# A change to a kernel

A Trainium2 kernel in raw Bass. Each change is traced through the code before it is run; then its result is given, and at the end why.

## The inputs

From the reference program:

~~~python
D_MODEL = 1024
BATCH = 1
SEQ = 512
DEPTH = 1
CHUNK = 64
N_META = 16
EPS = 1e-6
POOL_GROUPS = 4
POOL_WINDOWS = (2, 4, 8, 16)
POOL_WIDTH = D_MODEL // 4
POOL_GDIM = POOL_WIDTH // POOL_GROUPS
CONV_WIDTH = D_MODEL // 4
CONV_KSIZE = 31
FOX_HEADS = 8
FOX_HEAD_DIM = 64
FOX_WIDTH = FOX_HEADS * FOX_HEAD_DIM
Q_BLOCK = 128
N_BRANCH = 3
IN_SPLITS = (POOL_WIDTH, CONV_WIDTH, CONV_WIDTH, FOX_WIDTH, FOX_WIDTH, FOX_WIDTH, FOX_HEADS, N_BRANCH * D_MODEL)
N_IN = sum(IN_SPLITS)
N_GROUPS = 4
EXPERTS_PER_GROUP = 4
N_EXPERTS = N_GROUPS * EXPERTS_PER_GROUP
TOP_K = 2
EXPERT_HIDDEN = D_MODEL // 4
DEPTH_2 = 2
HEAD_DIM = 64
N_HEADS = D_MODEL // HEAD_DIM
A_KV_HEADS = 4
CMP_BLOCK = 32
CMP_STRIDE = 16
CMP_HIDDEN = 256
SEL_BLOCK = 64
N_SELECT = 16
WINDOW_A = 512
QUERY_BLOCK = 128
B_KV_HEADS = 2
WINDOW_B = 128
N_A_LAYERS = max(1, DEPTH_2 // 2)
D_FF = 2816
CONV_WIDTH_2 = 3
ROPE_THETA = 10000.0
NEG = -1e30
FORCE = 1e6
A_IN_COLS = sum(A_SPLIT)
def setup_inputs(seed=0):
    out = dict(first_inputs(seed))
    for name, value in second_inputs(seed + 1).items():
        if name != "x":
            out[name + "_2"] = value
    return out
def setup_inputs(seed=0):
    import zlib
    import numpy as np
    out = dict(_drawn_inputs(seed))
    spreads = {}
    factors = {'pool_b': 4.098,
     'conv_b': 4.715,
     'conv_ln_g': 3.561,
     'conv_ln_b': 4.772,
     'router_g_b': 3.297,
     'router_e_b': 8.0,
     'norm_attn_2': 7.506,
     'norm_ffn_2': 2.764,
     'kv_norm_2': 8.0,
     'b_sinks_2': 20.997,
     'ffn_conv_b_2': 2.81,
     'final_norm_2': 8.075}
    for name, (base, spread) in spreads.items():
        noise = np.random.default_rng([zlib.crc32(name.encode()), seed]).standard_normal(out[name].shape)
        drawn = base * np.exp(spread * noise) if base else spread * noise
        out[name] = jnp.asarray(drawn.astype(out[name].dtype))
    for name, factor in factors.items():
        out[name] = (out[name] * factor).astype(out[name].dtype)
    return out
~~~

## The kernel

This version passes the check below. Parts that the changes do not touch are left out, as marked.

~~~python
from contextlib import ExitStack
import numpy as np
import concourse.bass as bass
from concourse import mybir
F32 = mybir.dt.float32
F32R = mybir.dt.float32r
ALU = mybir.AluOpType
ACT = mybir.ActivationFunctionType
AX = mybir.AxisListType.X
P = 128
D = 1024
C = D // P
# ... lines 13 to 15 left out
QT = SEQ // P
HD = 64
EPS = 1e-6
NEG = -1e30
KC = 8
UNIT = KC * P
# ... lines 22 to 24 left out
N_EXP, EXP_HID = 16, 256
# ... lines 26 to 31 left out
SCALE = HD ** -0.5
# ... lines 33 to 43 left out
SLOTS = 4
AHEAD = 3
PICKS = 2
PAIRED = PICKS * SEQ
TILES = PAIRED // P
# ... lines 49 to 55 stand in the diff
        ("prio", 4), ("eps", 1), ("one", 1), ("slot", TILES), ("bound", TILES - 1), ("expert", N_EXP - 1), ("cell", CELLS),
        ("token", QT), ("cvalid", QT), ("cpos", 2 * CMP_B // 2)]
V0 = {}
N_VEC = 0
for _name, _count in VECS:
    V0[_name] = N_VEC
# ... lines 62 to 65 left out
C0 = {}
N_CONST = 0
for _name, _count in CONSTS:
# ... lines 69 to 75 stand in the diff
R = {}
N_RES = 0
for _name, _count in STAGES:
    R[_name] = N_RES
# ... lines 80 to 92 left out
ITEMS = {"fox": FOX_ITEMS, "nsa0": NSA_ITEMS, "nsa1": NSA_ITEMS, "swa": SWA_ITEMS}
# ... lines 94 to 102 left out
for _name, _items in ITEMS.items():
    A0[_name], Q0[_name], O0[_name], M0[_name] = _a, _q, _o, _m
    _n = len(_items) * CHUNKS[_name]
    _a, _q, _m = _a + _n, _q + CHUNKS[_name], _m + _n * MASKS[_name]
# ... lines 107 to 113 stand in the diff
for _name, _count in ALONE:
    L0[_name] = N_ALONE
    N_ALONE += _count
X0 = {"n1": 0, "n2": C, "na0": 2 * C, "nf0": 3 * C, "na1": 4 * C, "kv": 5 * C, "nf_1": 6 * C}
HID0 = {"pool": 0, "conv": 2, "merge": 4, "ffn0": 12, "ffn1": 12 + FC}
SQ0 = {"n1": 0, "ln": C, "n2": C + 2, "nf1": 2 * C + 2, "nf0": 3 * C + 2, "na1": 4 * C + 2, "nf_1": 5 * C + 2, "nfin": 6 * C + 2}
# ... lines 120 to 125 stand in the diff
    return M_UNITS if c == CELLS - 1 else 6 * c + 10
def hidden_result(c):
    return R["cells"] + (2 * c - 1 if c else 0)
# ... lines 129 to 132 left out
def build(nc, stream, experts, x_in, vecs_in, consts_in, invcnt_in, iota_in, out):
    with ExitStack() as ctx:
        def sb(name, shape, dt=F32):
            return ctx.enter_context(nc.sbuf_tensor(name, shape, dt))
        def sem(name):
            return ctx.enter_context(nc.semaphore(name))
        arena_at = (nc.sbuf_base + 31) // 32 * 32
        sb("arena", [P, 2 * FC * SEQ])
        HIDH = nc.alloc_sbuf_tensor_at("hid_hi", [P, FC * SEQ], F32R, offset=arena_at)
        HIDL = nc.alloc_sbuf_tensor_at("hid_lo", [P, FC * SEQ], F32R, offset=arena_at + FC * SEQ * 4)
        SPARE = nc.alloc_sbuf_tensor_at("spare", [P, C * T1], F32, offset=arena_at)
        raw_at = (nc.sbuf_base + 31) // 32 * 32
        raw = sb("raw", [P, SLOTS, UNIT])
        w_lo = nc.alloc_sbuf_tensor_at("w_lo", [P, SLOTS, UNIT], F32R, offset=raw_at)
        w_hi = sb("w_hi", [P, SLOTS, UNIT], F32R)
        x_at = (nc.sbuf_base + 31) // 32 * 32
        XH = sb("x_hi", [P, C, T1], F32R)
        XL = sb("x_lo", [P, C, T1], F32R)
        H = sb("resid", [P, C, T1])
        ev_at = (nc.sbuf_base + 31) // 32 * 32
        EV = sb("staged", [P, EV_SLOTS, 2 + T1])
        ts_at = (nc.sbuf_base + 31) // 32 * 32
# ... lines 155 to 157 left out
        vecs = sb("vecs", [P, N_VEC])
        consts = sb("consts", [P, N_CONST])
        gate48 = sb("gate48", [P, QT, 3 * NH])
        route = sb("route", [P, 12, QT, 16])
        ones2 = sb("ones_r", [P, P], F32R)
        gain_sq = sb("gain_squares", [P, C])
        one_root = sb("one_root", [P, 1])
# ... lines 165 to 170 stand in the diff
        low = FC * SEQ - C * T1
        cursor = [o_bytes]
        def over(name, shape, dt=F32, at=None):
# ... lines 174 to 192 left out
        glu = over("glu", [P, 2, KS - 1 + T1])
        sig = over("sig", [P, 2, T1])
        inv = over("inv_count", [P, 2, T1])
# ... lines 196 to 217 stand in the diff
            size = 4
            for s in shape[1:]:
                size *= s
            small[0] += -(-size // 32) * 32
            assert small[0] <= arena_at + 88 * KB
            return placed(name, small[0] - -(-size // 32) * 32, shape, dt)
# ... lines 224 to 226 left out
        SOFAR = brief("marks_before", [P, QT + 1, N_EXP])
        PLACE = brief("places", [P, QT, N_EXP])
        CHOSEN = brief("chosen_places", [P, QT, N_EXP])
        SLOT_OF = brief("slots_of_picks", [P, PICKS, QT])
        COUNT = brief("counts", [P, 3, N_EXP])
        CROSS = brief("crossings", [P, N_EXP - 1, TILES - 1])
# ... lines 233 to 239 stand in the diff
        q2_at = cursor[0]
        Q2 = over("q2", [P, 8, SEQ])
        ks_at = cursor[0]
        KSEL = over("k_sel", [P, 2, SEQ])
        KWIN = over("k_win", [P, 2, SEQ])
        VSEL = over("v_sel", [P, QT, 2 * P])
        VWIN = over("v_win", [P, QT, 2 * P])
# ... lines 247 to 265 left out
        PS = ctx.enter_context(nc.psum_tensor("psum", [P, 8, 512], F32))
# ... lines 267 to 278 left out
        lin_done = sem("lin_done")
        lin_free = sem("lin_free")
# ... lines 281 to 286 left out
        silu_done = sem("silu_done")
# ... lines 288 to 296 left out
        dve_ready = sem("dve_ready")
# ... lines 298 to 313 left out
        m_loaded = [sem(f"m_loaded{s}") for s in range(M_SLOTS)]
        iota_loaded = sem("iota_loaded")
        mw_hi = sem("mw_hi")
        m_ready = sem("m_ready")
# ... lines 318 to 331 stand in the diff
        y_hi = sem("y_hi")
        y_lo = sem("y_lo")
        def const(name, width=None, rows=P, start=0):
# ... lines 335 to 339 left out
        def moe_slot(kind, s):
            base, more = {"raw": (raw, raw_more), "hi": (w_hi, w_hi_more), "lo": (w_lo, w_lo_more)}[kind]
            return base[:, s, :] if s < SLOTS else more[:, s - SLOTS, :]
        def pair(r):
            return PS[:, 2 * (r % PAIRS):2 * (r % PAIRS) + 2, :]
# ... lines 345 to 363 left out
        def number(kind, i, n, per=1, count=A0):
# ... lines 365 to 371 left out
        def queries(kind, n):
            half, t = ITEMS[kind][n][0:2]
            q0 = P * t if kind != "fox" else META + P * (t - 1) if t else 0
            return QSTAGE[:, half, q0:q0 + P]
        def keys_of(kind, i, n):
            half, t = ITEMS[kind][n][0:2]
# ... lines 378 to 396 left out
        def values(kind, i, n, width, j):
            half = ITEMS[kind][n][0]
# ... lines 399 to 420 left out
        def out_place(kind, i, n):
            half, t = ITEMS[kind][n][0:2]
# ... lines 423 to 439 left out
        def _(sp):
            sp.dma_start(vecs[:, :], vecs_in).then_inc(vecs_loaded, 16)
            sp.dma_start(consts[:, 0:2 * P], consts_in[:, 0:2 * P]).then_inc(ones_loaded, 16)
            for i in range(4):
                sp.dma_start(H[:, 2 * i:2 * i + 2, :], x_in[:, 2 * i:2 * i + 2, :]).then_inc(x_loaded[i], 16)
            for s in range(SLOTS):
                sp.dma_start(raw[:, s, :], stream[s, :, :]).then_inc(raw_loaded[s], 16)
            sp.dma_start(inv[:, :, :], invcnt_in).then_inc(inv_loaded, 16)
            sp.dma_start(consts[:, 2 * P:], consts_in[:, 2 * P:]).then_inc(consts_loaded, 16)
            first = U["kc"] // SLOTS
            with sp.Fori(1, first) as i:
                for s in range(SLOTS):
                    sp.wait_ge(unit_used, i * SLOTS + (s + 1 - SLOTS))
                    sp.dma_start(raw[:, s, :], stream[i * SLOTS + s, :, :]).then_inc(raw_loaded[s], 16)
            for m in range(M_HID):
# ... lines 455 to 461 stand in the diff
                for u in range(6):
                    m = 6 * c - 2 + u
                    if m >= M_SLOTS:
                        sp.wait_ge(m_used, m + 1 - M_SLOTS)
                    sp.dma_start(moe_slot("raw", m % M_SLOTS), experts[bass.ds((now if u < M_HID else before) + u, 1), :, :].rearrange("o p n -> p (o n)"))\
                      .then_inc(m_loaded[m % M_SLOTS], 16)
            for m in range(M_UNITS - M_OUT, M_UNITS):
# ... lines 469 to 475 stand in the diff
                    sp.wait_ge(unit_used, i * SLOTS + (s + 1 - SLOTS))
                    sp.dma_start(raw[:, s, :], stream[i * SLOTS + s, :, :]).then_inc(raw_loaded[s], 16)
            for n in range(N_UNITS // SLOTS * SLOTS, N_UNITS):
                sp.wait_ge(unit_used, n + 1 - SLOTS)
                sp.dma_start(raw[:, n % SLOTS, :], stream[n, :, :]).then_inc(raw_loaded[n % SLOTS], 16)
            for c in range(0, C, 2):
                sp.wait_ge(h_ready, C + c + 2)
                sp.dma_start(out[:, c:c + 2, :], H[:, c:c + 2, META:T1]).then_inc(stored, 16)
            sp.wait_ge(stored, 16 * C // 2)
        @block.gpsimd
        def _(pool):
# ... lines 487 to 492 left out
            pool.memset(route[:, :, :, :], 0.0).then_inc(pads_zeroed, 1)
            pool.wait_ge(lin_done, L0["gath"] + C)
            for k in range(TILES):
                pool.memset(Y[:, k, :], 0.0).then_inc(y_zeroed, 1)
            pool.wait_ge(lin_done, L0["scat"] + C)
            pool.memset(EV[:, :, 0:2], 0.0).then_inc(pads_zeroed, 1)
        @block.tensor
        def _(pe):
            def take_pair(r):
                if not isinstance(r, int) or r >= PAIRS:
                    pe.wait_ge(lin_free, r - (PAIRS - 1))
            def three(outs_, slot, k, moving, start, stop):
                for p, (wt, part) in enumerate(((w_hi, 0), (w_hi, 1), (w_lo, 0))):
                    for o, m in zip(outs_, moving):
                        last = pe.matmul(o, wt[:, slot, k * P:(k + 1) * P], m[part], start=start and p == 0, stop=stop and p == 2,
                                         skip_group_check=True)
# ... lines 509 to 515 left out
            def unit(n, slot, r, rslot, t, src, ready=None, chunks=range(KC), first=True, last=True, ends=True):
# ... lines 517 to 520 left out
                for j, k in enumerate(chunks):
                    if ready is not None:
                        pe.wait_ge(ready[0], ready[1] + (j + 1) * (ready[2] if len(ready) > 2 else 1))
                    hi, lo = src(j)
                    mm = three(out_of(rslot, t), slot, k, moving_of(hi, lo, t), first and j == 0, last and j == len(chunks) - 1)
                mm.then_inc(unit_used if ends else lin_done, 1)
            def two_units(n, r, t, src, ready):
# ... lines 528 to 530 left out
                for k in range(KC):
                    pe.wait_ge(ready[0], ready[1] + k + 1)
                    hi, lo = src(k)
# ... lines 534 to 539 left out
            def turn(r, source, t):
                take_pair(r)
                tiles = token_tiles1() if t == T1 else [(P * i, 0, P * i, P) for i in range(QT)]
# ... lines 543 to 583 left out
            def attention(kind, results):
                body, depth, lag = len(ITEMS[kind]), DEPTH[kind], LAG[kind]
                nsa, fox = kind in ("nsa0", "nsa1"), kind == "fox"
                def step(i, n):
# ... lines 588 to 624 left out
                    if exists(kind, i, n - lag - 1) and not (meta and exists(kind, i, n - lag)):
# ... lines 626 to 638 left out
                        tiles = len(key_tiles(kind, m))
# ... lines 640 to 726 left out
            pe.wait_ge(dve_ready, 6)
            attention("fox", R["ot1"])
            turn_outputs(R["ot1"], 4, OT1[:, 1:QT + 1, :], T2)
            with pe.Fori(0, 4) as i:
                for m in range(2):
# ... lines 732 to 734 left out
                    pe.wait_ge(hid_ready, HID0["merge"])
                    pe.wait_ge(ev_used, E0["merge"])
# ... lines 737 to 741 left out
            unit(n, n % SLOTS, r, r % PAIRS, T2, x_of(T2), (x_ready, X0["n2"]))
            gathered_sum("n2", T2)
            pe.wait_ge(scaled, 2)
# ... lines 745 to 757 stand in the diff
            pe.matmul(pair(r)[:, 0, 0:QT * N_EXP], const("before"), MARK[:, :, :].rearrange("p t e -> p (t e)"), start=True, stop=False,
                      skip_group_check=True)
# ... lines 760 to 773 stand in the diff
                for i in range(QT):
                    for part, x in enumerate((XTH, XTL)):
                        for half in range(2):
# ... lines 777 to 782 stand in the diff
                    mm = pe.transpose(pair(hidden_result(c))[:, 1, j * P:(j + 1) * P], HE[:, c % 2, j * P:(j + 1) * P], ident)
                mm.then_inc(he_turned, 1)
# ... lines 785 to 808 stand in the diff
                            mm = pe.matmul(pair(r)[:, 0, :], x[:, part, f * P:(f + 1) * P], moe_slot(kind, s)[:, k * 512:(k + 1) * 512],
                                           start=f == 0 and p == 0, stop=f == C - 1 and p == 2, skip_group_check=True)
                    mm.then_inc(m_used, 1)
# ... lines 812 to 825 left out
            pe.wait_ge(tok_ready, TILES)
# ... lines 827 to 894 left out
            gathered_sum("nfin", T2)
        @block.scalar
# ... lines 897 to 903 stand in the diff
            def high_weights(n, i=None, per=0):
                if i is None and n >= N_UNITS:
# ... lines 906 to 911 left out
                act.activation(w_hi[:, slot, :], raw[:, slot, :], ACT.Copy).then_inc(hi_split, 1)
            def by_unit(n):
                act.wait_ge(unit_used, n + 1)
            def alone(l):
                act.wait_ge(lin_done, l + 1)
# ... lines 917 to 967 left out
            def attention(kind, following=None):
# ... lines 969 to 971 left out
                def step(i, n):
# ... lines 973 to 987 left out
                    if exists(kind, i, n - lag):
# ... lines 989 to 993 left out
                        tiles = key_tiles(kind, m)
                        if tiles[-1][2] is None:
                            cp = act.activation(turned_copy(m, P, None)[0:META, :], meta_turned(m), ACT.Copy)
                            tiles = tiles[:-1]
# ... lines 998 to 1049 left out
            def rope_results(name, n0, count, scale_from, between=None):
# ... lines 1051 to 1055 left out
                for n, (c, turned_) in enumerate(order):
# ... lines 1057 to 1061 left out
                    else:
                        by_unit(n0 + c)
                        stage((r0 + n) % PAIRS, e0 + n, (e0 + n) % EV_SLOTS, T2, back=1 if n else 0,
                              scale=SCALE if c >= scale_from else 1.0)
# ... lines 1066 to 1159 left out
            alone(L0["routerT"])
            r = R["routerT"]
            tiles = pair(r)[:, 0, :].rearrange("p (i n) -> p i n", i=QT)
# ... lines 1163 to 1196 stand in the diff
            cell_input(0)
            for c in range(CELLS):
                if c:
                    moe_high(6 * c + 1)
                    moe_high(6 * c + 2)
# ... lines 1202 to 1216 stand in the diff
            output_hi(TILES - 2)
            output_hi(TILES - 1)
            moe_ahead[0] = False
# ... lines 1220 to 1222 left out
            for c in range(C):
                act.wait_ge(lin_free, R["scat"] + c + 1)
# ... lines 1225 to 1228 left out
                act.activation(XH[:, c, META:T1], TS[:, c % 2, 0:T2], ACT.Copy).then_inc(hi_ready, 1)
            for c in range(4):
                r = R["kc"] + c if c < 2 else R["vc"] + c - 2
                if c == 2:
                    act.wait_ge(sq_used, S0["nf1"] + 2)
                    act.activation(TS[:, 2, 0:T2], pair(R["nf1"])[:, 0, :], ACT.Sqrt, bias=vec("eps"), scale=1.0 / D).then_inc(act_done, 1)
# ... lines 1235 to 1237 left out
                act.activation(EO[:, c, :, :], pair(r)[:, 0, :].rearrange("p (n a) -> p a n", a=2), ACT.Copy).then_inc(lin_free, 1)
# ... lines 1239 to 1244 left out
            def keep_tok2(c, ps):
                tiles = ps[:, 0, :].rearrange("p (i n) -> p i n", i=QT)
                if c == 0:
                    act.activation(gate48[:, :, :], tiles[:, :, 0:3 * NH], ACT.Sigmoid).then_inc(lin_free, 1)
                else:
                    v, half = (VSEL, VWIN)[(c - 1) // 2], (c - 1) % 2
# ... lines 1251 to 1281 left out
            def kv_high(c):
                for x in kv_chunks(c):
                    act.wait_ge(y_ready, X0["kv"] + x + 1)
                    act.activation(o_hi(x, T2), TS[:, x % 2, 0:T2], ACT.Copy).then_inc(hi_ready, 1)
# ... lines 1286 to 1298 left out
            act.activation(V3[:, :, :], pair(r + 3)[:, 0, :].rearrange("p (i n) -> p i n", i=QT), ACT.Copy).then_inc(lin_free, 2)
# ... lines 1300 to 1303 left out
            root("nfin", R["nfin"], T2, D)
        @block.vector
        def _(dve):
# ... lines 1307 to 1315 stand in the diff
                    return
                if i is None and n >= U["kc"] and moe_ahead[0]:
                    moe_low(n - U["kc"])
# ... lines 1319 to 1323 left out
            def then(ins):
                steps[0] = steps[0] + 1
                ins.then_inc(dve_step, 1)
                dve.wait_ge(dve_step, steps[0])
# ... lines 1328 to 1379 left out
            def attention(kind):
# ... lines 1381 to 1383 left out
                def step(i, n):
                    if exists(kind, i, n - late):
                        a = number(kind, i, n - late)
                        c, m = home(kind, i, n - late)
                        half, t = ITEMS[kind][m][0:2]
# ... lines 1389 to 1400 left out
                    if exists(kind, i, n):
                        a = number(kind, i, n)
                        half, t = ITEMS[kind][n][0:2]
# ... lines 1404 to 1406 left out
                        own = s[:, keys - width:keys]
# ... lines 1408 to 1427 left out
                    if kind != "fox" and exists(kind, i, n - 2):
# ... lines 1429 to 1434 left out
                        if nsa:
                            half, t, b = ITEMS[kind][m]
# ... lines 1437 to 1579 left out
            with dve.Fori(0, 4) as i:
                for m in range(2):
# ... lines 1582 to 1593 left out
                    hi = HIDH[:, bass.ds(i * (2 * T1) + (C + m) * T1, T2)]
                    lo = HIDL[:, bass.ds(i * (2 * T1) + (low - (C - m) * T1), T2)]
# ... lines 1596 to 1634 left out
            dve.tensor_tensor(less[:, :, 4:8], rest, wide(val[2]), ALU.subtract).then_inc(act_asked, 1)
            dve.wait_ge(act_done, DONE0["router"] + 1)
# ... lines 1637 to 1650 left out
                                   group.unsqueeze(3).to_broadcast([P, NTT, N_GRP, PER_GRP]), ALU.mult))
            def by_group(ap):
                return ap.rearrange("p t (g e) -> p t g e", g=N_GRP)
# ... lines 1654 to 1675 stand in the diff
            then(dve.tensor_copy(counts, pair(r)[:, 1, 0:N_EXP]))
            then(dve.tensor_tensor_scan(upto, consts[:, C0["ones"]:C0["ones"] + 1].to_broadcast([P, N_EXP]), counts, 0.0, ALU.mult, ALU.add))
            then(dve.tensor_tensor(under, upto, counts, ALU.subtract))
            def tiled(ap, n=QT):
                return ap.unsqueeze(1).to_broadcast([P, n, N_EXP])
            dve.tensor_tensor(PLACE[:, :, :], pair(r)[:, 0, 0:QT * N_EXP].rearrange("p (t e) -> p t e", t=QT), tiled(under), ALU.add)\
               .then_inc(lin_free, 1)
            dve.wait_ge(lin_free, r + 1)
            for pick in range(PICKS):
                then(dve.tensor_tensor(CHOSEN[:, :, :], PLACE[:, :, :], PICK[:, pick, :, :], ALU.mult))
                then(dve.tensor_reduce(SLOT_OF[:, pick, :], CHOSEN[:, :, :], AX, ALU.add))
            dve.wait_ge(iota_loaded, 16)
            for i in range(QT):
# ... lines 1689 to 1694 stand in the diff
            then(dve.tensor_tensor(CROSS[:, :, :], under[:, 1:N_EXP].unsqueeze(2).to_broadcast([P, inner, TILES - 1]),
                                   row("bound", TILES - 1).unsqueeze(1).to_broadcast([P, inner, TILES - 1]), ALU.is_ge))
# ... lines 1697 to 1703 left out
            dve.tensor_copy(WALK[:, :, 0:CELLS], CELL[:, :, :]).then_inc(walk_ready, 1)
            own, after = (OWN[:, k, :, :] for k in range(2))
            slot = row("slot", TILES).unsqueeze(2).to_broadcast([P, TILES, N_EXP])
# ... lines 1707 to 1727 stand in the diff
            def hidden_lo(c):
# ... lines 1729 to 1738 stand in the diff
                if c == 0:
                    dve.wait_ge(y_zeroed, TILES)
# ... lines 1741 to 1746 left out
            def output_lo(k):
                dve.wait_ge(y_hi, k + 1)
                dve.tensor_tensor(YL[:, k, :], Y[:, k, :], YH[:, k, :].bitcast(F32), ALU.subtract).then_inc(y_lo, 1)
            def slot_tokens(k):
                dve.tensor_scalar(TOK[k // 4][:, k % 4, :], IOTA[:, 0:SEQ], TOKEN[:, k:k + 1], None, ALU.is_equal).then_inc(tok_ready, 1)
            for c in range(CELLS):
                if c:
                    moe_low(6 * c + 1)
# ... lines 1755 to 1767 stand in the diff
            freed(CELLS - 1)
            dve.wait_ge(m_used, hidden_done(CELLS - 1))
# ... lines 1770 to 1776 left out
            def next_input(c):
                if c:
                    add_both(c - 1)
                dve.wait_ge(lin_free, R["scat"] + c + 1)
# ... lines 1781 to 1785 left out
                dve.tensor_tensor(XL[:, c, META:T1], TS[:, c % 2, 0:T2], XH[:, c, META:T1].bitcast(F32), ALU.subtract).then_inc(x_ready, 1)
# ... lines 1787 to 1798 left out
                dve.tensor_tensor(H[:, c, META:T1], H[:, c, META:T1], pair(R["scat"] + c)[:, 0, :], ALU.add).then_inc(lin_free, 1)
# ... lines 1800 to 1981 left out
    half = HD // 2
# ... lines 1983 to 1998 left out
        lo = HD * (g % 2)
# ... lines 2000 to 2014 left out
        lo = HD * (g % 2)
# ... lines 2016 to 2030 left out
~~~

## The check

Each version is built for the chip and then run in the instruction-level simulator with its race detector on. The run must end, and the outputs must be finite and agree with the reference within bounds. A version can fail by a data race, a semaphore race, a deadlock, NaN or inf, wrong values, a read of memory that it has not written, or a refusal by the build. The simulator fills memory that was never written with NaN and refuses most reads of bytes that still belong to an earlier tile.

## Change 1, to the kernel above

~~~diff
--- before.py
+++ after.py
@@ -49,7 +49,9 @@
 CELLS = TILES + N_EXP - 1
 M_HID, M_OUT = 4, 2
 M_UNITS = CELLS * (M_HID + M_OUT)
-M_SLOTS = 6
+M_SLOTS = 8
+M_SPLIT = 5
+FOUND = 2 * N_EXP + 4
 VECS = [("norm1", 8), ("norm2", 8), ("final1", 8), ("attn0", 8), ("ffn0", 8), ("kv", 8), ("attn1", 8), ("ffn1", 8),
         ("final2", 8), ("pool_b", 2), ("pool_s", 2), ("conv_b", 2), ("ln_g", 2), ("ln_b", 2), ("conv_w", 2 * KS),
         ("bforget", 1), ("fw0", 2 * FC * 4), ("fw1", 2 * FC * 4), ("sink", NH), ("rbias", N_GRP + N_EXP),
@@ -69,7 +71,7 @@
     C0[_name] = N_CONST
     N_CONST += _count
 STAGES = [("n1", 1), ("in1", 11), ("pool", 2), ("v1", 8), ("ln", 1), ("k1a", 1), ("lnv", 1), ("k1b", 3), ("ot1", 4), ("merge", 48), ("wo1", 8),
-          ("n2", 1), ("router", 1), ("routerT", 1), ("xt", QT), ("rank", 1), ("slots", 1), ("gath", C), ("cells", 2 * CELLS), ("scat", C),
+          ("n2", 1), ("router", 1), ("routerT", 1), ("xt", 2 * QT), ("rank", 1), ("gath", C), ("slots", 1), ("cells", 2 * CELLS), ("scat", C),
           ("kc", 2), ("nf1", 1), ("vc", 2), ("tok2", 10), ("cmp", 7), ("rope2", 24), ("wo2", 8),
           ("nf0", 1), ("ffn0_in", 2 * FC), ("ffn0_out", 8), ("na1", 1), ("q3", 16), ("kv3", 4), ("wo3", 8),
           ("nf_1", 1), ("ffn1_in", 2 * FC), ("ffn1_out", 8), ("nfin", 1)]
@@ -107,7 +109,7 @@
     _o += _n // 3 if _items is NSA_ITEMS else _n
 def at(i, stride, base=0):
     return i * stride + base
-ALONE = [("pool", 2), ("v1", 4), ("ln", 1), ("ot1", 4), ("merge", 16), ("routerT", 1), ("xt", QT), ("rank", 1), ("slots", 1), ("gath", C), ("scat", C), ("tok2", 5), ("cmp", 3),
+ALONE = [("pool", 2), ("v1", 4), ("ln", 1), ("ot1", 4), ("merge", 16), ("routerT", 1), ("xt", 2 * QT), ("rank", 1), ("gath", C), ("slots", 1), ("scat", C), ("tok2", 5), ("cmp", 3),
          ("rope2", 12), ("q3", 8), ("k3", 1), ("v3", 1)]
 L0 = {}
 N_ALONE = 0
@@ -120,6 +122,13 @@
 SUMS = {"n1": 2, "ln": 2, "n2": 2, "nf1": 2, "nf0": 2, "na1": 2, "nf_1": 2, "nfin": 2}
 S0 = {_name: sum(list(SUMS.values())[:_i]) for _i, _name in enumerate(SUMS)}
 ADD0 = {_name: _i * (C - 2) for _i, _name in enumerate(("n1", "n2", "nf0", "na1", "nf_1", "nfin"))}
+def split_before(m):
+    if m < M_HID:
+        return m
+    step, u = divmod(m + 2, 6)
+    return M_SPLIT * step - 1 + u - (u > M_HID) if m < M_UNITS - M_OUT else M_SPLIT * CELLS - 1 + (m == M_UNITS - 1) * 0
+def split_unit(m):
+    return m < M_UNITS and (m < M_HID or (m + 2) % 6 != M_HID if m < M_UNITS - M_OUT else m == M_UNITS - 1)
 def hidden_done(c):
     return M_HID if c == 0 else 6 * c + 2
 def output_done(c):
@@ -165,6 +174,7 @@
         one_exp = sb("one_exp", [P, 1])
         stat = sb("stat", [P, 3, len(NSA_ITEMS)])
         WSLOT = sb("slot_weight", [P, TILES, N_EXP])
+        RSLOT = sb("slot_root", [P, TILES])
         TOKEN = sb("slot_token", [P, TILES])
         WALK = sb("cell_walk", [P, 2, CELLS + 1], mybir.dt.int32)
         o_bytes, end_bytes = C * T1 * 4, 2 * FC * SEQ * 4 - C * T1 * 4
@@ -196,22 +206,22 @@
         def placed(name, offset, shape, dt=F32):
             return nc.alloc_sbuf_tensor_at(name, shape, dt, offset=offset)
         KB = 1024
-        XGH = placed("x_slots_hi", arena_at, [P, TILES, D], F32R)
+        XG = placed("x_slots", arena_at, [P, TILES, D])
         XTH = placed("x_token_hi", arena_at + 32 * KB, [P, QT, D], F32R)
         XTL = placed("x_token_lo", arena_at + 48 * KB, [P, QT, D], F32R)
         GAT = placed("slot_of_token", arena_at + 64 * KB, [P, QT, PAIRED], F32R)
-        XGL = placed("x_slots_lo", x_at, [P, TILES, D], F32R)
         YH = placed("y_slots_hi", arena_at, [P, TILES, D], F32R)
         Y = placed("y_slots", arena_at + 32 * KB, [P, TILES, D])
         YL = placed("y_slots_lo", arena_at + 32 * KB, [P, TILES, D], F32R)
-        raw_more = placed("raw_more", arena_at + 64 * KB, [P, M_SLOTS - SLOTS, UNIT])
-        w_lo_more = placed("w_lo_more", arena_at + 64 * KB, [P, M_SLOTS - SLOTS, UNIT], F32R)
-        w_hi_more = placed("w_hi_more", arena_at + 72 * KB, [P, M_SLOTS - SLOTS, UNIT], F32R)
-        XC = [placed("x_cell_even", arena_at + 80 * KB, [P, 2, D], F32R), placed("x_cell_odd", ev_at, [P, 2, D], F32R)]
+        raw_more = placed("raw_more", x_at, [P, M_SLOTS - SLOTS, UNIT])
+        w_lo_more = placed("w_lo_more", x_at, [P, M_SLOTS - SLOTS, UNIT], F32R)
+        w_hi_more = placed("w_hi_more", x_at + 16 * KB, [P, M_SLOTS - SLOTS, UNIT], F32R)
+        XC = [placed("x_cell_even", ev_at, [P, 2, D], F32R), placed("x_cell_odd", arena_at + 80 * KB, [P, 2, D], F32R)]
         TOK = [placed("token_of_slot_a", arena_at + 80 * KB, [P, 4, SEQ], F32R), placed("token_of_slot_b", ev_at, [P, 4, SEQ], F32R)]
         HE = placed("cell_hidden", ts_at, [P, 2, EXP_HID])
-        HTH = placed("cell_hidden_hi", ts_at + 2 * KB, [P, 2, 2, P], F32R)
-        HTL = placed("cell_hidden_lo", ts_at + 4 * KB, [P, 2, 2, P], F32R)
+        HT = placed("cell_hidden_turned", ts_at + 2 * KB, [P, 2, P])
+        HTH = placed("cell_hidden_hi", ts_at + 3 * KB, [P, 2, P], F32R)
+        HTL = placed("cell_hidden_lo", ts_at + 4 * KB, [P, 2, P], F32R)
         IOTA = placed("iota", sq_at, [P, PAIRED])
         small = [arena_at + 80 * KB]
         def brief(name, shape, dt=F32):
@@ -233,7 +243,7 @@
         ORDER = brief("crossing_order", [P, N_EXP - 1])
         PAST = brief("experts_past", [P, CELLS, N_EXP - 1])
         CELL = brief("cell_of", [P, 2, CELLS])
-        COMB = brief("comb_parts", [P, QT, 2 * N_EXP + 2], F32R)
+        COMB = brief("comb_parts", [P, QT, FOUND], F32R)
         OWN = brief("slot_expert", [P, 2, TILES, N_EXP])
         RSTD = brief("token_root", [P, QT])
         cursor[0] = o_bytes
@@ -318,14 +328,15 @@
         m_used = sem("m_used")
         walk_ready = sem("walk_ready")
         ident_copied = sem("ident_copied")
-        xt_hi = sem("xt_hi")
+        weights_placed = sem("weights_placed")
         gat_ready = sem("gat_ready")
-        gathered_hi = sem("gathered_hi")
         y_zeroed = sem("y_zeroed")
         cell_x = sem("cell_x")
+        x_hi_ready = sem("x_hi_ready")
         he_ready = sem("he_ready")
         he_turned = sem("he_turned")
         ht_hi = sem("ht_hi")
+        ht_copied = sem("ht_copied")
         ht_ready = sem("ht_ready")
         y_added = sem("y_added")
         tok_ready = sem("tok_ready")
@@ -455,7 +466,7 @@
                 sp.wait_ge(unit_used, U["kc"] + m + 1 - SLOTS)
                 sp.dma_start(moe_slot("raw", m), experts[m, :, :]).then_inc(m_loaded[m], 16)
             sp.wait_ge(walk_ready, 1)
-            sp.wait_ge(lin_done, L0["gath"] + C)
+            sp.wait_ge(lin_done, L0["xt"] + 2 * QT)
             for c in range(1, CELLS):
                 before = sp.value_load(WALK[0:1, 1, c - 1:c], min_val=0, max_val=6 * (N_EXP - 1))
                 now = sp.value_load(WALK[0:1, 1, c:c + 1], min_val=0, max_val=6 * (N_EXP - 1))
@@ -469,7 +480,7 @@
                 sp.wait_ge(m_used, m + 1 - M_SLOTS)
                 sp.dma_start(moe_slot("raw", m % M_SLOTS), experts[6 * N_EXP + m - M_UNITS, :, :]).then_inc(m_loaded[m % M_SLOTS], 16)
             for s in range(SLOTS):
-                sp.wait_ge(m_used, M_UNITS - M_SLOTS + 1 + s)
+                sp.wait_ge(m_used, (M_UNITS - 1 - s) // M_SLOTS * M_SLOTS + s + 1)
                 sp.dma_start(raw[:, s, :], stream[first * SLOTS + s, :, :]).then_inc(raw_loaded[s], 16)
             with sp.Fori(first + 1, N_UNITS // SLOTS) as i:
                 for s in range(SLOTS):
@@ -745,13 +756,13 @@
             turn(R["routerT"], spare(0, T2), T2)
             pe.wait_ge(ident_copied, 1)
             for i in range(QT):
-                r = R["xt"] + i
-                take_pair(r)
-                for c in range(C):
-                    for part, x in enumerate((XH, XL)):
+                for part, x in enumerate((XH, XL)):
+                    r = R["xt"] + 2 * i + part
+                    take_pair(r)
+                    for c in range(C):
                         mm = pe.matmul(pair(r)[:, c // 4, c % 4 * P:(c % 4 + 1) * P], x[:, c, META + i * P:META + (i + 1) * P], IDM[:, :],
-                                       start=part == 0, stop=part == 1, skip_group_check=True)
-                mm.then_inc(lin_done, 1)
+                                       start=True, stop=True)
+                    mm.then_inc(lin_done, 1)
             pe.wait_ge(dve_ready, 7)
             r = R["rank"]
             take_pair(r)
@@ -760,14 +771,8 @@
             sofar = SOFAR[:, :, :].rearrange("p t e -> p (t e)")
             pe.matmul(pair(r)[:, 0, 0:QT * N_EXP], const("ones"), sofar[:, 0:QT * N_EXP], start=False, stop=True, skip_group_check=True)
             pe.matmul(pair(r)[:, 1, 0:N_EXP], const("ones"), sofar[:, QT * N_EXP:], start=True, stop=True).then_inc(lin_done, 1)
-            r = R["slots"]
-            take_pair(r)
-            pe.wait_ge(gat_ready, QT + 1)
-            for k in range(TILES):
-                for i in range(QT):
-                    mm = pe.matmul(pair(r)[:, 0, k * 34:(k + 1) * 34], GAT[:, i, k * P:(k + 1) * P], COMB[:, i, :], start=i == 0, stop=i == QT - 1,
-                                   skip_group_check=True)
-            mm.then_inc(lin_done, 1)
+            pe.wait_ge(gat_ready, QT)
+            pe.wait_ge(lin_free, R["rank"])
             for c in range(C):
                 r = R["gath"] + c
                 take_pair(r)
@@ -777,6 +782,14 @@
                             mm = pe.matmul(pair(r)[:, half, :], x[:, i, c * P:(c + 1) * P], GAT[:, i, half * 512:(half + 1) * 512],
                                            start=i == 0 and part == 0, stop=i == QT - 1 and part == 1, skip_group_check=True)
                 mm.then_inc(lin_done, 1)
+            r = R["slots"]
+            take_pair(r)
+            pe.wait_ge(gat_ready, QT + 1)
+            for k in range(TILES):
+                for i in range(QT):
+                    mm = pe.matmul(pair(r)[:, 0, k * FOUND:(k + 1) * FOUND], GAT[:, i, k * P:(k + 1) * P], COMB[:, i, :], start=i == 0,
+                                   stop=i == QT - 1, skip_group_check=True)
+            mm.then_inc(lin_done, 1)
             def turn_hidden(c):
                 pe.wait_ge(he_ready, c + 1)
                 for j in range(2):
@@ -785,24 +798,30 @@
             def cell_outputs(c):
                 r, b = output_result(c), c % 2
                 take_pair(r)
+                pe.wait_ge(ht_copied, c + 1)
+                m = output_done(c) - M_OUT
+                s = m % M_SLOTS
+                pe.wait_ge(m_loaded[s], 16 * (m // M_SLOTS + 1))
+                for half in range(2):
+                    mm = pe.matmul(pair(r)[:, half, :], HT[:, b, :], moe_slot("raw", s)[:, half * 512:(half + 1) * 512], start=True, stop=False,
+                                   skip_group_check=True)
+                mm.then_inc(m_used, 1)
+                m, s = m + 1, (m + 1) % M_SLOTS
                 pe.wait_ge(ht_ready, c + 1)
-                for j in range(M_OUT):
-                    m = output_done(c) - M_OUT + j
-                    s = m % M_SLOTS
-                    pe.wait_ge(m_ready, m + 1)
-                    for p, (kind, hidden) in enumerate((("hi", HTH), ("hi", HTL), ("lo", HTH))):
-                        for half in range(2):
-                            mm = pe.matmul(pair(r)[:, half, :], hidden[:, b, j, :], moe_slot(kind, s)[:, half * 512:(half + 1) * 512],
-                                           start=j == 0 and p == 0, stop=j == M_OUT - 1 and p == 2, skip_group_check=True)
-                    mm.then_inc(m_used, 1)
+                pe.wait_ge(m_ready, split_before(m) + 1)
+                for p, (kind, hidden) in enumerate((("hi", HTH), ("hi", HTL), ("lo", HTH))):
+                    for half in range(2):
+                        mm = pe.matmul(pair(r)[:, half, :], hidden[:, b, :], moe_slot(kind, s)[:, half * 512:(half + 1) * 512],
+                                       start=False, stop=p == 2, skip_group_check=True)
+                mm.then_inc(m_used, 1)
             for c in range(CELLS):
                 r, x = hidden_result(c), XC[c % 2]
                 take_pair(r)
-                pe.wait_ge(cell_x, 2 * c + 2)
+                pe.wait_ge(cell_x, c + 1)
                 for u in range(M_HID):
                     m = hidden_done(c) - M_HID + u
                     s = m % M_SLOTS
-                    pe.wait_ge(m_ready, m + 1)
+                    pe.wait_ge(m_ready, split_before(m) + 1)
                     for k in range(2):
                         f = 2 * u + k
                         for p, (kind, part) in enumerate((("hi", 0), ("hi", 1), ("lo", 0))):
@@ -897,7 +916,7 @@
         def _(act):
             moe_ahead = [True]
             def moe_high(m):
-                if m < M_UNITS:
+                if split_unit(m):
                     s = m % M_SLOTS
                     act.wait_ge(m_loaded[s], 16 * (m // M_SLOTS + 1))
                     act.activation(moe_slot("hi", s), moe_slot("raw", s), ACT.Copy).then_inc(mw_hi, 1)
@@ -1163,34 +1182,41 @@
             for slot, a, w in ((0, 0, N_GRP), (1, N_GRP, N_EXP)):
                 act.activation(route[:, slot, :, 0:w], tiles[:, :, a:a + w], ACT.Copy)
             act.activation(RSTD[:, :], tiles[:, :, 32], ACT.Copy).then_inc(lin_free, 1)
+            def turned_input(i, part):
+                alone(L0["xt"] + 2 * i + part)
+                act.activation((XTH, XTL)[part][:, i, :], pair(R["xt"] + 2 * i + part).rearrange("p a n -> p (a n)"), ACT.Copy).then_inc(lin_free, 1)
+            for part in range(2):
+                turned_input(0, part)
             act.wait_ge(act_asked, 5)
             act.activation(route[:, 4, :, 0:8], route[:, 3, :, 0:8], ACT.Exp).then_inc(act_done, 1)
-            act.wait_ge(lin_free, r + 1)
-            for i in range(QT):
-                alone(L0["xt"] + i)
-                act.activation(XTH[:, i, :], pair(R["xt"] + i).rearrange("p a n -> p (a n)"), ACT.Copy, scale=RSTD[:, i:i + 1]).then_inc(xt_hi, 1)
+            for i in range(1, QT):
+                for part in range(2):
+                    turned_input(i, part)
             for c in range(C):
                 alone(L0["gath"] + c)
-                act.activation(XGH[:, :, c * P:(c + 1) * P], pair(R["gath"] + c).rearrange("p a (k n) -> p (a k) n", k=4), ACT.Copy)\
-                   .then_inc(gathered_hi, 1)
+                act.activation(XG[:, :, c * P:(c + 1) * P], pair(R["gath"] + c).rearrange("p a (k n) -> p (a k) n", k=4), ACT.Copy).then_inc(lin_free, 1)
+            for m in range(4, 7):
+                moe_high(m)
+            tile_of = [None] * CELLS
             def cell_input(c):
                 if c == 0:
                     act.wait_ge(lin_free, R["gath"] + C)
                     act.wait_ge(walk_ready, 1)
                     tile = 0
                 else:
-                    tile = act.value_load(WALK[0:1, 0, c:c + 1], min_val=0, max_val=TILES - 1)
+                    tile = tile_of[c] = act.value_load(WALK[0:1, 0, c:c + 1], min_val=0, max_val=TILES - 1)
+                if c == 1:
+                    act.wait_ge(weights_placed, 1)
                 if c > 1:
                     act.wait_ge(m_used, hidden_done(c - 2))
-                for part, x in enumerate((XGH, XGL)):
-                    act.activation(XC[c % 2][:, part, :], x[:, :, :].rearrange("p k n -> p (k n)")[:, bass.ds(tile * D, D)], ACT.Copy)\
-                       .then_inc(cell_x, 1)
+                act.activation(XC[c % 2][:, 0, :], XG[:, :, :].rearrange("p k n -> p (k n)")[:, bass.ds(tile * D, D)], ACT.Copy).then_inc(x_hi_ready, 1)
             def hidden_hi(c):
                 act.wait_ge(he_turned, c + 1)
                 if c > 1:
                     act.wait_ge(m_used, output_done(c - 2))
-                act.activation(HTH[:, c % 2, :, :], pair(hidden_result(c))[:, 1, 0:EXP_HID].rearrange("p (j n) -> p j n", j=2), ACT.Copy)\
-                   .then_inc(ht_hi, 1)
+                tiles = pair(hidden_result(c))[:, 1, 0:EXP_HID]
+                act.activation(HTH[:, c % 2, :], tiles[:, P:2 * P], ACT.Copy).then_inc(ht_hi, 1)
+                act.activation(HT[:, c % 2, :], tiles[:, 0:P], ACT.Copy).then_inc(ht_copied, 1)
             def output_hi(k):
                 act.wait_ge(y_added, k + N_EXP)
                 act.activation(YH[:, k, :], Y[:, k, :], ACT.Copy).then_inc(y_hi, 1)
@@ -1202,15 +1228,21 @@
                     hidden_hi(c - 1)
                 if c + 1 < CELLS:
                     cell_input(c + 1)
-                if c:
-                    moe_high(6 * c + 3)
-                moe_high(6 * c + 4)
+                for m in range(6 * c + 3, 6 * c + 5):
+                    if c:
+                        moe_high(m)
                 act.wait_ge(m_used, hidden_done(c))
+                if c == 0:
+                    act.wait_ge(lin_free, R["slots"] + 1)
+                    act.wait_ge(weights_placed, 1)
+                tile = 0 if c == 0 else tile_of[c]
                 if c > 1:
                     act.wait_ge(he_turned, c - 1)
-                act.activation(HE[:, c % 2, :], pair(hidden_result(c))[:, 0, 0:EXP_HID], ACT.Silu).then_inc(silu_done, 1)
-                moe_high(6 * c + 5)
-                moe_high(6 * c + 6)
+                act.activation(HE[:, c % 2, :], pair(hidden_result(c))[:, 0, 0:EXP_HID], ACT.Silu, scale=RSLOT[:, bass.ds(tile, 1)])\
+                   .then_inc(silu_done, 1)
+                if c:
+                    moe_high(6 * c + 5)
+                    moe_high(6 * c + 6)
                 if c >= N_EXP + 1:
                     output_hi(c - N_EXP - 1)
             hidden_hi(CELLS - 1)
@@ -1307,9 +1339,9 @@
             steps = [0]
             moe_ahead = [True]
             def moe_low(m):
-                if m < M_UNITS:
+                if split_unit(m):
                     s = m % M_SLOTS
-                    dve.wait_ge(mw_hi, m + 1)
+                    dve.wait_ge(mw_hi, split_before(m) + 1)
                     dve.tensor_tensor(moe_slot("lo", s), moe_slot("raw", s), moe_slot("hi", s).bitcast(F32), ALU.subtract).then_inc(m_ready, 1)
             def low_weights(n, i=None, per=0):
                 if i is None and n >= N_UNITS:
@@ -1654,22 +1686,15 @@
             for pick, top in enumerate((top1, top2)):
                 dve.tensor_tensor(by_group(PICK[:, pick, :, :]), top.unsqueeze(2).to_broadcast([P, NTT, N_GRP, PER_GRP]),
                                   group.unsqueeze(3).to_broadcast([P, NTT, N_GRP, PER_GRP]), ALU.mult)
-                then(dve.tensor_copy(COMB[:, :, 2 * N_EXP + pick], vecs[:, V0["token"]:V0["token"] + QT]))
+            then(dve.memset(SOFAR[:, 0, :], 0.0))
             then(dve.tensor_tensor(MARK[:, :, :], PICK[:, 0, :, :], PICK[:, 1, :, :], ALU.add))
-            then(dve.memset(SOFAR[:, 0, :], 0.0))
             for i in range(QT):
                 ins = dve.tensor_tensor(SOFAR[:, i + 1, :], SOFAR[:, i, :], MARK[:, i, :], ALU.add)
                 if i < QT - 1:
                     then(ins)
                 else:
                     ins.then_inc(dve_ready, 1)
-            comb = route[:, 11, :, :]
-            then(dve.tensor_copy(COMB[:, :, 0:N_EXP], comb))
-            dve.tensor_tensor(COMB[:, :, N_EXP:2 * N_EXP], comb, COMB[:, :, 0:N_EXP].bitcast(F32), ALU.subtract).then_inc(gat_ready, 1)
-            for i in range(QT):
-                dve.wait_ge(xt_hi, i + 1)
-                dve.scalar_tensor_tensor(out=XTL[:, i, :], in0=pair(R["xt"] + i).rearrange("p a n -> p (a n)"), scalar=RSTD[:, i:i + 1],
-                                         in1=XTH[:, i, :].bitcast(F32), op0=ALU.mult, op1=ALU.subtract).then_inc(lin_free, 1)
+            dve.wait_ge(dve_ready, 7)
             dve.wait_ge(lin_done, L0["rank"] + 1)
             r = R["rank"]
             counts, upto, under = (COUNT[:, k, :] for k in range(3))
@@ -1689,6 +1714,13 @@
                 then(dve.tensor_scalar(GAT[:, i, :], IOTA[:, :], SLOT_OF[:, 0, i:i + 1], None, ALU.is_equal))
                 dve.scalar_tensor_tensor(out=GAT[:, i, :], in0=IOTA[:, :], scalar=SLOT_OF[:, 1, i:i + 1], in1=GAT[:, i, :].bitcast(F32),
                                          op0=ALU.is_equal, op1=ALU.add).then_inc(gat_ready, 1)
+            comb = route[:, 11, :, :]
+            dve.tensor_copy(COMB[:, :, 2 * N_EXP], vecs[:, V0["token"]:V0["token"] + QT])
+            dve.tensor_copy(COMB[:, :, 2 * N_EXP + 1], vecs[:, V0["token"]:V0["token"] + QT])
+            dve.tensor_copy(COMB[:, :, 2 * N_EXP + 2], RSTD[:, :])
+            then(dve.tensor_copy(COMB[:, :, 0:N_EXP], comb))
+            dve.tensor_tensor(COMB[:, :, 2 * N_EXP + 3], RSTD[:, :], COMB[:, :, 2 * N_EXP + 2].bitcast(F32), ALU.subtract)
+            dve.tensor_tensor(COMB[:, :, N_EXP:2 * N_EXP], comb, COMB[:, :, 0:N_EXP].bitcast(F32), ALU.subtract).then_inc(gat_ready, 1)
             def row(name, n):
                 return vecs[:, V0[name]:V0[name] + n]
             inner = N_EXP - 1
@@ -1707,21 +1739,31 @@
             then(dve.tensor_tensor(own, slot, tiled(under, TILES), ALU.is_ge))
             then(dve.tensor_tensor(after, slot, tiled(upto, TILES), ALU.is_ge))
             then(dve.tensor_tensor(own, own, after, ALU.subtract))
+            for m in range(4, 7):
+                moe_low(m)
+            def cell_input(c):
+                tile = 0
+                if c:
+                    tile = tile_of[c] = dve.value_load(WALK[0:1, 0, c:c + 1], min_val=0, max_val=TILES - 1)
+                dve.wait_ge(x_hi_ready, c + 1)
+                dve.tensor_tensor(XC[c % 2][:, 1, :], XG[:, :, :].rearrange("p k n -> p (k n)")[:, bass.ds(tile * D, D)],
+                                  XC[c % 2][:, 0, :].bitcast(F32), ALU.subtract).then_inc(cell_x, 1)
+            tile_of = [0] * CELLS
+            dve.wait_ge(lin_free, R["gath"] + C)
+            cell_input(0)
             dve.wait_ge(lin_done, L0["slots"] + 1)
-            found = pair(R["slots"])[:, 0, 0:TILES * 34].rearrange("p (k n) -> p k n", k=TILES)
+            found = pair(R["slots"])[:, 0, 0:TILES * FOUND].rearrange("p (k n) -> p k n", k=TILES)
             then(dve.tensor_copy(TOKEN[:, :], found[:, :, 2 * N_EXP]))
             then(dve.tensor_copy(after, found[:, :, 0:N_EXP]))
-            dve.tensor_tensor(after, after, found[:, :, N_EXP:2 * N_EXP], ALU.add).then_inc(lin_free, 1)
+            then(dve.tensor_tensor(after, after, found[:, :, N_EXP:2 * N_EXP], ALU.add))
+            then(dve.tensor_copy(RSLOT[:, :], found[:, :, 2 * N_EXP + 2]))
+            dve.tensor_tensor(RSLOT[:, :], RSLOT[:, :], found[:, :, 2 * N_EXP + 3], ALU.add).then_inc(lin_free, 1)
             dve.wait_ge(lin_free, R["slots"] + 1)
-            then(dve.tensor_tensor(WSLOT[:, :, :], own, after, ALU.mult))
-            for c in range(C):
-                dve.wait_ge(gathered_hi, c + 1)
-                dve.tensor_tensor(XGL[:, :, c * P:(c + 1) * P], pair(R["gath"] + c).rearrange("p a (k n) -> p (a k) n", k=4),
-                                  XGH[:, :, c * P:(c + 1) * P].bitcast(F32), ALU.subtract).then_inc(lin_free, 1)
-            tile_of = [None] * CELLS
+            then(dve.tensor_tensor(own, own, after, ALU.mult))
+            dve.tensor_tensor(WSLOT[:, :, :], own, RSLOT[:, :].unsqueeze(2).to_broadcast([P, TILES, N_EXP]), ALU.mult).then_inc(weights_placed, 1)
+            dve.wait_ge(weights_placed, 1)
             def hidden_gate(c):
                 dve.wait_ge(silu_done, c + 1)
-                tile_of[c] = dve.value_load(WALK[0:1, 0, c:c + 1], min_val=0, max_val=TILES - 1)
                 dve.scalar_tensor_tensor(out=HE[:, c % 2, :], in0=pair(hidden_result(c))[:, 0, EXP_HID:2 * EXP_HID],
                                          scalar=WSLOT[:, :, :].rearrange("p k e -> p (k e)")[:, bass.ds(tile_of[c] * (N_EXP - 1) + c, 1)],
                                          in1=HE[:, c % 2, :], op0=ALU.mult, op1=ALU.mult).then_inc(he_ready, 1)
@@ -1729,10 +1771,11 @@
                 dve.wait_ge(ht_hi, c + 1)
                 if c > 1:
                     dve.wait_ge(m_used, output_done(c - 2))
-                dve.tensor_tensor(HTL[:, c % 2, :, :], pair(hidden_result(c))[:, 1, 0:EXP_HID].rearrange("p (j n) -> p j n", j=2),
-                                  HTH[:, c % 2, :, :].bitcast(F32), ALU.subtract).then_inc(ht_ready, 1)
+                dve.tensor_tensor(HTL[:, c % 2, :], pair(hidden_result(c))[:, 1, P:2 * P], HTH[:, c % 2, :].bitcast(F32), ALU.subtract)\
+                   .then_inc(ht_ready, 1)
             def freed(c):
                 dve.wait_ge(ht_ready, c + 1)
+                dve.wait_ge(ht_copied, c + 1)
                 dve.sem_inc(lin_free, 1)
             def output_add(c):
                 dve.wait_ge(m_used, output_done(c))
@@ -1755,13 +1798,18 @@
                     moe_low(6 * c + 2)
                     hidden_lo(c - 1)
                     freed(c - 1)
+                if c + 1 < CELLS:
+                    cell_input(c + 1)
+                if c:
                     moe_low(6 * c + 3)
-                moe_low(6 * c + 4)
+                    moe_low(6 * c + 4)
                 if c > 1:
                     output_add(c - 2)
-                moe_low(6 * c + 5)
+                if c:
+                    moe_low(6 * c + 5)
                 hidden_gate(c)
-                moe_low(6 * c + 6)
+                if c:
+                    moe_low(6 * c + 6)
                 if c >= N_EXP + 1:
                     output_lo(c - N_EXP - 1)
             hidden_lo(CELLS - 1)
~~~

### Trace

1. Hunks in order.
 - Constants: `M_SLOTS` 6→8, `M_SPLIT`, `FOUND`=36. `STAGES`/`ALONE`: xt 4→8, slots after gath. New `split_before`, `split_unit`, `RSLOT`.
 - Layout: `XG` replaces `XGH`/`XGL`. `raw_more`/`w_lo_more`/`w_hi_more` move to `x_at`, `XC` places swap, `HT` is new, and `COMB` is 36 wide.
 - Semaphores: `weights_placed`, `x_hi_ready` and `ht_copied` appear; `xt_hi` and `gathered_hi` go.
 - SP: waits on xt and on the refill change.
 - PE: hi and lo are turned separately, slots follow gath, and the first output unit reads raw fp32.
 - ACT: `turned_input`, `XG` copies, `cell_input` hi only, `HTH` then `HT` copies, Silu with `scale=RSLOT`.
 - DVE: `COMB` later, new `cell_input`, `RSLOT`, `WSLOT` times root, `freed` also waits `ht_copied`.

2. Unit counts. Step c≥1 holds units 6c-2..6c+3; u=4 is unsplit. `split_before(4)`=4, `split_before(9)`=5-1+5-1=8 (units 0..7), `split_before(136)`=5·23-1=114=4+5·22, and `split_before(137)`=114 with 136 unsplit. Explicit splits 4,5,6 precede the loop; c=1 does 7..12 and c=22 does 133..138, where 138 is refused. The counts match `mw_hi` and `m_ready`.

3. Slot reuse. Unit m waits `m_used` ≥ m-7, so unit m-8 is consumed. PE consumes hidden(c) units 6c-2..6c+1, then outputs(c-1) units 6c+2, 6c+3, which is unit order. Final refill waits: s=0 gives 137 (unit 136), s=1 gives 138 (unit 137), s=2 gives 131 (unit 130), s=3 gives 132 (unit 131). Each is the last user of its slot.

4. Space. `raw_more` is 4·4096=16384 B at `x_at`; `w_hi_more` ends at 32768; `XH`+`XL` are 2·16896=33792 B. Is `XH` still read when units 4..7 land? SP waits `lin_done` ≥ `L0["xt"]`+8, after the last turning matmul. `HT` spans 2..3 KB, `HTH` 3..4 and `HTL` 4..5, inside the old 6 KB. The slots result is 8·36=288 columns, inside one bank.

5. `XC` even at `ev_at` is written at cell 0, after all gathers. `XC` odd covers the small routing tensors at 80 KB; `if c == 1: act.wait_ge(weights_placed, 1)` follows the last reads of `COMB`, `OWN` and `RSTD`. Later `TOK` writes start behind `dve.wait_ge(m_used, hidden_done(CELLS - 1))`, as far as printed.

6. `lin_free` order. ACT frees xt and DVE frees rank, and these may interleave. Can `pe.wait_ge(lin_free, R["rank"])` be met with an xt copy outstanding? By count alone, yes. However, `gat_ready` ≥ 4 comes first, and DVE reaches it only past `dve.wait_ge(lin_free, r + 1)`, the full total. Nothing after rank can add an increment before that. Slots is freed only after DVE saw `R["gath"] + C`. The result total grows by four; with pairs of two of eight banks, the pair of later results is unchanged.

7. The removed `act.wait_ge(lin_free, r + 1)` guarded ACT's read of `RSTD`. The reader is now DVE, behind the wait of step 6. In `COMB`, column 34 is copied before a `then(...)`, whose wait precedes the subtraction into column 35. Column 35 completes before the increment on the next instruction, by queue order.

8. Deadlock by hand. DVE: `gat_ready` 5, `walk_ready`, low of 4..6, then `x_hi_ready` 1. ACT: gath copies, high of 4..6 (SP needs only `walk_ready` and xt), then `cell_input(0)`. DVE then takes slots and gives `weights_placed`, which ACT needs for `cell_input(1)`. At c=1, unit 7 is already loaded; unit 9 needs `m_used` 2 and unit 10 needs 3, both from hidden(0). Unit 12 needs 5, and ACT reaches it after `hidden_done(1)`=8. At c=22 the same distances hold. No cycle appears.

9. `dve.value_load` of `WALK` for c=1: is the DVE's own write complete? `x_hi_ready` ≥ 1 came from ACT after `walk_ready`, and DVE waited on it. Closed.

10. Values. Silu gets the slot root; the up half gets own·weight·root. Root is columns 34+35, and each slot has one token because `PAIRED` slots are all filled. `HT` is hidden tile 0 with unit `output_done-2`, and `HTH`/`HTL` are tile 1 with the next. Accumulation starts on the raw unit and stops at p==2.

11. `YH` over `XG`: `YH[k]` is written after `y_added` ≥ k+16. Tile k is read by cells up to k+15, and DVE's `cell_input(k+15)` precedes that add. Closed.

12. PSUM sharing in a cell. ACT issues `HTH <- tiles[:, P:2*P]` with `ht_hi`, then `HT <- tiles[:, 0:P]` with `ht_copied`. Both read `pair(hidden_result(c))[:, 1, ...]`. DVE's `hidden_lo` waits `ht_hi` ≥ c+1 and, for c>1, an old `m_used`; it then reads `[:, 1, P:2 * P]`. Is the `HT` read ordered with it? `ht_copied` is waited on DVE only in `freed`, called after `hidden_lo`. PE's wait on it is no help either. For c=0, the `HTH` completion releases DVE just as ACT begins `HT`, so both engines read one bank on all four quadrants. Columns differ, but the Trainium skill's PSUM page says a ScalarE read with a VectorE read on one bank and quadrant collides even at disjoint columns, and may return wrong data. Before the change one ACT read preceded the DVE read. This stays open for all 23 cells.

13. The other paired readers: Silu then `hidden_gate` is ordered by `silu_done`, gath and xt are read by ACT alone, and slots by DVE alone. PE's next writes wait `lin_free`, which now includes `ht_copied`.

14. Weighing. Layout, counts and progress close. The one access left unordered is the `HT` copy against `hidden_lo` in bank 1 of the hidden pair, first met at cell 0. The remaining doubt is whether the detector counts two reads as a bank conflict. The forecast is a PSUM bank conflict.

Verdict before the run: it fails with a data race (chance of passing: 42 in 100).

### Result

The version failed with a data race.

~~~text
PsumBankConflict: PSUM bank conflict (core 0): DVE READ(psum) and the earlier Activation READ(psum) both use PSUM bank 3, partitions 0-31, and nothing orders them: the earlier instruction is Activation instruction #352 and engine DVE is only synchronized with Activation instructions through #351.
Prior Instruction I-10096 : ACT Activation out=[dt.float32@cell_hidden_turned_80_set:[[256, 128], [1, 128]]] in=[dt.float32@psum_set+1536:[[4096, 128], [1, 128]], 0, 1, 0] func=ActivationFunctionType.Copy  update:S[ht_copied]++1
Current Instruction I-14240 : DVE TensorTensor wait:S[ht_hi]>=1 out=[dt.float32r@cell_hidden_lo_82_set:[[256, 128], [1, 128]]] in=[dt.float32@psum_set+1664:[[4096, 128], [1, 128]], dt.float32@cell_hidden_hi_81_set:[[256, 128], [1, 128]]] op=AluOpType.subtract  update:S[ht_ready]++1
~~~

## Trying a fix

Step 12 found this fault. #352 is the `HT` copy (offset +1536, `ht_copied`); DVE is ordered only through #351, the `HTH` copy whose `ht_hi` it awaits before reading +1664 in bank 3. The counted copy must be the later one, so `HT` has to be issued first.

~~~diff
--- before.py
+++ after.py
@@ -1216,6 +1216,6 @@
                     act.wait_ge(m_used, output_done(c - 2))
                 tiles = pair(hidden_result(c))[:, 1, 0:EXP_HID]
+                act.activation(HT[:, c % 2, :], tiles[:, 0:P], ACT.Copy).then_inc(ht_copied, 1)
                 act.activation(HTH[:, c % 2, :], tiles[:, P:2 * P], ACT.Copy).then_inc(ht_hi, 1)
-                act.activation(HT[:, c % 2, :], tiles[:, 0:P], ACT.Copy).then_inc(ht_copied, 1)
             def output_hi(k):
                 act.wait_ge(y_added, k + N_EXP)
~~~

ACT runs in queue order, so `ht_hi` now covers both reads of bank 1 of the hidden pair before `hidden_lo` reads it, in every cell, the last included. Both copies still follow the `m_used` wait that protects their buffers. No count, place or wait changes, and no cycle is added. The main risk is a second fault past cell 0, in the slot rotation, the moved buffers or the mixed fp32 accumulation; the trace closed the first two by hand. Chance of passing: 79 in 100.

The patched version passed the check.

The passing run confirms that issuing the `HT` copy first orders both ACT reads before `hidden_lo`, and that no second fault lay behind the first in the check; the patched version was not run on a chip. The patch cures the fault and keeps the whole change. The overlap that it takes away, of the `HT` copy with DVE's subtraction, is the forbidden one. A wait on `ht_copied` in `hidden_lo` before the subtraction would order the same two reads. The printed code shows no other place with this fault.

## Why change 1 failed

The deciding rule comes from the Trainium skill's PSUM page: two engines must not access one bank and quadrant at once, two reads included, even at disjoint columns. Before the change a single ACT copy read both halves and incremented `ht_hi` itself, so DVE's wait covered every ACT read of the bank. That page measured such ScalarE and VectorE reads ending with error 1004 and mostly wrong data. A chip would be harmed whenever the two reads overlap.

The trace in hindsight. The forecast was right. Step 12 decided it, and named the reported pair and cell 0. The result settles step 14's doubt whether two reads count as a bank conflict: they do. The patched version leaves the `lin_free` waits as the change wrote them, so its pass agrees with step 6's argument that the interleaved increments are harmless. It also supports the closures of steps 2, 3, 8 and 10 on counts, progress and values. Step 5 rested partly on left-out lines for `TOK`, and said so.

To carry over. When a change splits one PSUM evacuation into two copies with separate semaphores, check that the waits of another engine before it touches the same bank and quadrant cover both copies, even if both engines only read disjoint columns. A semaphore on the copy issued last covers both when one in-order engine issues them; a wait on each semaphore does so too.
